# A change to a kernel

A Trainium2 kernel in raw Bass. Each change is traced through the code before it is run; then its result is given, and at the end why.

## The inputs

From the reference program:

~~~python
D_MODEL = 2048
BATCH = 1
SEQ = 256
DEPTH = 1
HYENA_WIDTH = 1024
HYENA_ORDER = 2
HYENA_EMB = 33
HYENA_FILTER_HIDDEN = 64
HYENA_FAST_DECAY = 0.3
HYENA_SLOW_DECAY = 1.5
HYENA_TARGET = 1e-2
MLSTM_WIDTH = 1024
MLSTM_HEADS = 4
MLSTM_HEAD_DIM = MLSTM_WIDTH // MLSTM_HEADS
MLSTM_CHUNK = 128
N_MLSTM_GATES = 4 * MLSTM_HEADS
SHORT_CONV = 3
SHORT_CONV_CH = 3 * HYENA_WIDTH + 2 * MLSTM_WIDTH
IN_COLS = SHORT_CONV_CH + 2 * MLSTM_WIDTH + N_MLSTM_GATES + 2 * D_MODEL
FFN_HIDDEN = -(-8 * D_MODEL // (3 * 256)) * 256
RMS_EPS = 1e-6
GLA_HEADS = 4
GLA_DK = D_MODEL // 16
GLA_DV = D_MODEL // 8
GLA_GATE_RANK = 16
GLA_GATE_TAU = 16.0
GLA_CHUNK = 64
CONV_WIDTH = 4
NSA_HEADS = 8
NSA_KV_HEADS = 2
NSA_GROUP = NSA_HEADS // NSA_KV_HEADS
NSA_HEAD_DIM = 128
CMP_BLOCK = 32
CMP_STRIDE = 16
CMP_HIDDEN = 128
SEL_BLOCK = 64
SEL_TOPK = 16
WINDOW = 512
Q_BLOCK = 128
D_FF = -(-8 * D_MODEL // (3 * 256)) * 256
EPS = 1e-6
NEG = -1e30
GLA_QK = GLA_HEADS * GLA_DK
def setup_inputs(seed=0):
    out = dict(first_inputs(seed))
    for name, value in second_inputs(seed + 1).items():
        if name != "x":
            out[name + "_2"] = value
    return out
def setup_inputs(seed=0):
    import zlib
    import numpy as np
    out = dict(_drawn_inputs(seed))
    spreads = {}
    factors = {'filt_freq1': 2.897,
     'attn_norm_g_2': 4.616,
     'gla_gate_w2_2': 3.555,
     'gla_gate_b_2': 171.818,
     'gla_norm_g_2': 6.566,
     'nsa_q_norm_g_2': 8.0,
     'nsa_kc_norm_g_2': 200.0,
     'nsa_ks_norm_g_2': 25.232,
     'nsa_kw_norm_g_2': 23.407,
     'cmp_k_pos_2': 8.0,
     'cmp_v_pos_2': 21.688,
     'ffn_norm_g_2': 13.413}
    for name, (base, spread) in spreads.items():
        noise = np.random.default_rng([zlib.crc32(name.encode()), seed]).standard_normal(out[name].shape)
        drawn = base * np.exp(spread * noise) if base else spread * noise
        out[name] = jnp.asarray(drawn.astype(out[name].dtype))
    for name, factor in factors.items():
        out[name] = (out[name] * factor).astype(out[name].dtype)
    return out
~~~

## The kernel

This version passes the check below. Parts that the changes do not touch are left out, as marked.

~~~python
from contextlib import ExitStack
import math
import numpy as np
import concourse.bass as bass
from concourse import mybir
F32 = mybir.dt.float32
F32R = mybir.dt.float32r
I32 = mybir.dt.int32
U8 = mybir.dt.uint8
U16 = mybir.dt.uint16
ALU = mybir.AluOpType
ACT = mybir.ActivationFunctionType
AX = mybir.AxisListType
T = 256
KB = 1024
NEG = -1.0e30
EPS = 1e-6
RU = 16
SU = 8
# ... lines 20 to 30 stand in the diff
    n = 0
    for name, k in (("norm1", 16), ("norm2", 16), ("normf", 16), ("attn", 16), ("ffn", 16),
                    ("cw0", 40), ("cw1", 40), ("cw2", 40), ("cb", 40), ("hb", 16),
                    ("gw0", 16), ("gw1", 16), ("gw2", 16), ("gw3", 16), ("gb", 4), ("gng", 2),
# ... lines 35 to 40 left out
class Signal:
    def __init__(self, sem):
        self.sem, self.n, self.at, self.counted = sem, 0, {}, None
    def restart(self):
        self.n, self.at, self.counted = 0, {}, self.at
    def mark(self, *steps):
        self.n += 1
        for s in steps:
            s = s if isinstance(s, tuple) else (s,)
            assert s not in self.at, s
            self.at[s] = self.n
        return self.sem, 1
    def done(self, *step):
        if self.counted is None:
            return self.sem, 1
        return self.sem, self.counted[step]
    def has(self, *step):
        return self.counted is not None and step in self.counted
# ... lines 59 to 79 left out
    def tiles(self, n):
        for k in range(n):
            yield k
            self.i += 1
            self.passed.update(self.marks.get(self.i, ()))
            self.due += self.rate
            while self.due >= 1.0:
                self.due -= 1.0
                next(self.side, None)
# ... lines 89 to 92 left out
def build(nc, A, out):
    with ExitStack() as ctx:
        def sem(name):
            return ctx.enter_context(nc.semaphore(name))
        wt, m, hy, ml, gl, ns = stages = [
            Stage(sem, n) for n in ("weights", "main", "hyena", "mlstm", "gla", "nsa")]
# ... lines 99 to 105 stand in the diff
        def at(name, shape, dt, off):
            return nc.alloc_sbuf_tensor_at(name, shape, dt, offset=off)
        def bump(name, shape, dt=F32):
            t = at(name, shape, dt, cur[0])
# ... lines 110 to 112 left out
        WH = bump("WH", [128, NSPL, SU * 128], F32R)
        WL = bump("WL", [128, NSPL, SU * 128], F32R)
        hn_off = cur[0]
        HNH = bump("HNH", [128, 16, T], F32R)
        HNL = bump("HNL", [128, 16, T], F32R)
        HNP = at("HNP", [128, 4, 8, T], U16, hn_off)
# ... lines 119 to 131 left out
        cur[0] = xt_off = (cur[0] + 511) // 512 * 512
        XT = bump("XT", [128, 16, T])
        X = at("X", [128, 2, 2048], F32, xt_off)
        arena = cur[0]
        limit = nc.sbuf_usable_end
        def ar(name, shape, kb, dt=F32):
# ... lines 138 to 143 stand in the diff
        def sb(turn):
            return PB[3 + turn % 5]
# ... lines 146 to 150 left out
        def f32(ap):
            return ap.bitcast(F32)
# ... lines 153 to 169 left out
        def flat(x):
            return x.rearrange("p a n -> p (a n)")
# ... lines 172 to 226 left out
        MXP = at("MXP", [128, 4, 8, T], U16, arena + 8 * KB)
        MXF = ar("MXF", [128, 16, T], 44)
# ... lines 229 to 240 stand in the diff
        ZP = at("ZP", [128, 2, 2, 512], U16, arena + 88 * KB)
        ZTP = at("ZTP", [128, 8, T], U16, arena + 40 * KB)
# ... lines 243 to 308 left out
        both_halves = order.index(("w_in2", 4))
        summed, wider = {}, set()
        for stage, name in ((1, "w_gu"), (3, "w_gu2")):
            for j in range(1, 11):
# ... lines 313 to 319 stand in the diff
            slots = NSPL + MORE if n in wider else NSPL
            if n in summed:
                splits += [((*summed[n], i), 16 * n + t, slots) for t, i in STARTS.items()]
            elif n - 1 not in summed and name != "w_cmp":
                splits += [((2 * n + half,), 16 * n + 8 * half, slots) for half in range(2)]
        slot, slot_before, first_in_slot, due, tile = {}, {}, {}, {}, 0
        held = [(-1, None)] * (NSPL + MORE)
        for s, (key, first, slots) in enumerate(splits):
            place = min(range(slots), key=lambda p: held[p][0])
            slot[key], slot_before[key] = place, held[place][1]
            if place >= NSPL and held[place][0] < s - 50:
                first_in_slot[key] = 1 if first < 16 * order.index(("w_gu2", 0)) else 3
            held[place] = s, key
            if s > 10:
                tile = max(tile, splits[s - slots + 1][1], first - 24 if slots == NSPL else 0)
# ... lines 335 to 344 left out
            return RAW[:, raw_place[n], :] if raw_place[n] < NRAW else RAWX[:, :]
# ... lines 346 to 354 stand in the diff
        half = SU * 128
        def source(key):
            if len(key) == 1:
                n, k = divmod(key[0], 2)
                return raw_at(n)[:, k * half:(k + 1) * half]
            gate, up = (raw_at(n) for n in pair_of(*key[:3]))
            x, k = {"b11": (gate, 0), "b21": (gate, 1), "b22": (up, 1), "t1": (up, 0), "t2": (up, 1), "t3": (gate, 0),
                    "t4": (gate, 1)}[BLOCKS[key[3]]]
            return x[:, k * half:(k + 1) * half]
        def low_of(key):
            raw, hi = source(key), wh(key)
            if key[0] // 2 != both_halves or len(key) > 1:
                return wl(key), raw, f32(hi)
            raw, hi = (x.rearrange("p (t s c) -> p t s c", s=2, c=64)[:, :, 1, :] for x in (raw, hi))
# ... lines 369 to 371 left out
        def low_half(*key):
            return (wt.pool if by_pool(key) else wt.dve).done("wl", *key)
        NT = {}
# ... lines 375 to 432 left out
        def sync(e):
            w = Walk()
            def raw(n):
# ... lines 436 to 441 left out
                elif p in summed:
# ... lines 443 to 449 stand in the diff
                    e.wait_ge(*low_half(2 * p))
                    e.wait_ge(*low_half(2 * p + 1))
                e.dma_start(raw_at(n), A[name][i]).then_inc(raw_landed[raw_place[n]], 16)
            def tiles(n):
                for k in w.tiles(n):
                    for n in raw_due.get(w.i, ()):
                        raw(n)
                    yield k
            def run(n):
                for _ in tiles(n):
                    pass
            def filter_loads(q):
# ... lines 462 to 464 left out
                e.dma_start(WIN[:, :, :, :], A["win"][qt]).then_inc(landed["win"], 16)
                if q:
                    e.wait_ge(*hy.dve.done("w3l", q - 1))
                e.dma_start(W3[:, :, :], A["filt_w3"][:, o, :, qt * 256:(qt + 1) * 256]).then_inc(landed["w3"], 16)
            def values_turned(blk):
# ... lines 470 to 472 left out
                e.dma_start(VPT[:, :, :, :, :].rearrange("p s k c n -> p (s k c) n"),
                            VP[:, :, :, :, :].rearrange("p s k c n -> p (s k c n)"),
                            transpose=True).then_inc(landed["values"], 16)
# ... lines 476 to 492 left out
            def mlstm():
                e.wait_ge(*hy.dve.done("end"))
                e.dma_start(MSK[:, :, :, :], A["mmask"]).then_inc(landed["mmask"], 16)
                e.dma_start(SEL[:, :, :], A["sel4"]).then_inc(landed["sel4"], 16)
                yield from idle(49)
            def first_half(n):
                e.dma_start(RAW[:, n, 0:half], A["w_in_a"][n][:, 0:half]).then_inc(landed[f"first{2 * n}"], 16)
# ... lines 500 to 533 left out
            def projected_turned(g):
                for h in range(2):
                    e.wait_ge(*m.act.done("pr planes", g, h))
                    e.dma_start(PRT[:, :, h * 128:h * 128 + 128], PRP[:, h, :, :].rearrange("p s n -> p (s n)"),
                                transpose=True).then_inc(landed["projected"], 16)
# ... lines 539 to 548 left out
            for g in range(4):
                e.dma_start(X[:, :, columns(g)], A["x"][:, :, columns(g)]).then_inc(landed[f"xx{g}"], 16)
            def turned_by_dma(dst, planes, *name):
                if by_dma.index(name):
                    e.wait_ge(*turn_before(*name))
                for h in range(2):
                    e.wait_ge(*m.act.done("planes", *name, h))
                    e.dma_start(dst[:, :, h * 128:h * 128 + 128], planes[:, h, :, :].rearrange("p s n -> p (s n)"),
                                transpose=True).then_inc(landed["planes"], 16)
# ... lines 558 to 569 stand in the diff
                for k in tiles(96):
                    if g and k == 4:
# ... lines 572 to 581 left out
            for g in range(4):
                if g >= 2:
# ... lines 584 to 589 stand in the diff
                    if g == 0 and k == 60:
                        e.wait_ge(*turn_landed("z", 1, 10))
                        gains(0)
                        gains(1)
                    if g and k == 36:
                        if g == 1:
                            e.wait_ge(*wt.pe.done("nt", NT["gu1"] + 43))
                        turned_by_dma(HNP[:, g - 1, :, :], TMP, "hn", 2, g - 1)
            e.wait_ge(*wt.pe.done("nt", NT["dn1"] + 7))
            e.dma_start(LM4[:, :, :], A["lmask"]).then_inc(landed["lmask"], 16)
            e.dma_start(RST[:, :], A["reset"]).then_inc(landed["reset"], 16)
            e.dma_start(GW2[:, :], A["gla_gate_w2"]).then_inc(landed["gw2"], 16)
            e.dma_start(AM[:, :], A["amask"]).then_inc(landed["amask"], 16)
            e.dma_start(POS[:, :, :], A["posT"]).then_inc(landed["pos"], 16)
            e.dma_start(CW2[:, :, :], A["cmp_w2"]).then_inc(landed["cw2"], 16)
            e.dma_start(SUM4[:, :], A["sum4"]).then_inc(landed["sum4"], 16)
            e.dma_start(CM[:, :, :, :], A["cmask"]).then_inc(landed["cmask"], 16)
            run(9 * 16)
            w.marks = second_marks(w.i)
            w.beside(second(w, other_levels(), other_outputs(), other_compression(), other_heads(w)), 1.3)
            for name, j, first, of in SECOND:
                run(of)
# ... lines 612 to 616 left out
                            e.wait_ge(*wt.pe.done("nt", NT["nq1"] + 1))
                        turned_by_dma(HNP[:, g - 1, :, :], XP, "hn", 3, g - 1)
# ... lines 619 to 624 stand in the diff
                for h in range(2):
                    e.wait_ge(*m.dve.done("x", "dn2", g, h))
                    e.dma_start(out[:, h, columns(g)], X[:, h, columns(g)]).then_inc(stored, 16)
            e.wait_ge(stored, 128)
        def tensor(e):
# ... lines 630 to 643 left out
            def ntile(o, hi, lo, ks, steps, ready=None, hooks={}):
                for n in w.tiles(len(ks)):
# ... lines 646 to 649 left out
                    last, end = n == len(ks) - 1, r == SU - 1
                    if ready:
                        ready(k)
                    if r == 0:
                        e.wait_ge(*low_half(u))
                    e.matmul(o, wh((u,))[:, c], hi[:, k, :], start=n == 0, stop=False)
                    t = e.matmul(o, wh((u,))[:, c], lo[:, k, :], start=False, stop=last)
                    if last or end:
                        t.then_inc(*wt.pe.mark(*(steps if last else ()), *([("unit", u)] if end else ())))
            def tile_row(nt, n=16, ready=None, hooks={}):
                main_free(nt)
                ntile(mb(nt)[:, 0:T], HNH, HNL, range(n), [("nt", nt)], ready, hooks)
# ... lines 662 to 664 left out
            def first_group(banks):
                ready = hn_ready(0)
                for n in w.tiles(64):
# ... lines 668 to 671 left out
                    for r in range(2):
# ... lines 673 to 676 left out
                        for h in range(2):
                            o, x = banks[h][:, 0:512], slice(h * 128, (h + 1) * 128)
                            if h == 0 and (r == 0 or u < 2):
                                e.wait_ge(*wt.act.done("wh", u, *([r] if u < 2 else [])))
# ... lines 681 to 688 left out
            def group(nt, hi, lo, K, ready=None, hooks={}, banks=None, part=None, in_turn=False):
                first, count = part or (0, 4 * K)
                for n in w.tiles(count):
# ... lines 692 to 695 left out
                    h, pair = divmod(q // 4, 2) if p == K // 4 - 1 or p == 0 and not in_turn else (q // 4 % 2, q // 8)
# ... lines 697 to 702 left out
                    for r in range(2):
# ... lines 704 to 706 left out
                        if h == 0 and r == 0:
                            e.wait_ge(*wt.act.done("wh", u))
                        e.matmul(o, hi[:, k, x], WH[:, s, c], start=k == 0, stop=False)
                        e.matmul(o, lo[:, k, x], WH[:, s, c], start=False, stop=False)
                        if h == 0 and r == 0:
                            e.wait_ge(*low_half(u))
                        t = e.matmul(o, hi[:, k, x], WL[:, s, c], start=False, stop=k == K - 1)
                    steps = ([("nt", nt + h)] if k == K - 1 else []) + ([("unit", u)] if h else [])
                    if steps:
                        t.then_inc(*wt.pe.mark(*steps))
            def summed_group(stage, j, gu):
                nt = NT[gu] + 4
                banks = {2: mb(nt), 3: mb(nt + 1), 4: mb(nt + 2), 1: PB[3], 5: PB[4], 6: PB[5], 7: PB[6], 8: PB[7]}
                def bank_free(q):
                    if j > 1:
                        e.wait_ge(*(m.act if q == 1 else m.dve).done("taken", stage, j - 1, q))
                    elif q in (2, 3, 4):
                        main_free(nt + q - 2)
                    else:
# ... lines 726 to 758 stand in the diff
                        if n % 4:
# ... lines 760 to 772 stand in the diff
                            t = e.matmul(banks[q][:, :], HNH[:, k, x], wl((u,))[:, c], start=False, stop=k == 15)
                        steps = ([("product", stage, j, q)] if k == 15 else []) + ([("unit", u)] if h else [])
                        if j == 10 and q == 8 and k == 15:
                            steps.append(("nt", nt + 39))
# ... lines 777 to 783 stand in the diff
                    for h in range(2):
# ... lines 785 to 791 left out
            def turn_x(stage, step, g):
                turn(("hn", stage), X, g, lambda h: e.wait_ge(*m.dve.done(*step, g, h)))
# ... lines 794 to 845 left out
            def hyena():
# ... lines 847 to 855 left out
                for blk in range(8):
# ... lines 857 to 870 left out
                    banks = [wide_bank("bu", blk, 0), wide_bank("bu", blk, 1)]
# ... lines 872 to 1025 left out
            def values(h):
# ... lines 1027 to 1188 left out
            for name, j, first, of in SECOND:
# ... lines 1190 to 1199 left out
                elif name == "cmp":
# ... lines 1201 to 1204 left out
                    for l in w.tiles(of):
                        l += first
                        p, r = divmod(w.i, RU)
                        if r == 0:
                            e.wait_ge(*raw_is_there(p))
# ... lines 1210 to 1230 left out
            ffn(3, "mn", "gu2", "dn2")
        def scalar(e):
            w = Walk()
            def high(*key):
                if key in ((2,), (4,)):
# ... lines 1236 to 1249 stand in the diff
                    for key in due.get(w.i, ()):
                        high(*key)
                    yield k
            def run(n):
                for _ in tiles(n):
                    pass
            def normed(stage, k, gain, x, scale=True):
                e.activation(HNH[:, k, :], x, ACT.Copy, scale=vec(gain, k)).then_inc(*m.act.mark(("hn", stage, k)))
            def filter_high(q):
                e.wait_ge(landed["w3"], 16 * (q + 1))
# ... lines 1260 to 1267 left out
            def values_split(blk):
                j = 2 * (blk % 4)
                if blk:
                    e.wait_ge(landed["values"], 16 * blk)
# ... lines 1272 to 1542 left out
            def projected(g, hs=range(2)):
# ... lines 1544 to 1579 left out
            def short_conv(g, k):
                at = {0: 17, 1: 9}.get(g, 6)
                if k in (at, at + 3):
                    projected_split(g, (k - at) // 3)
                at = {4: 39, 9: 39}.get(g, 42)
# ... lines 1585 to 1724 left out
            def ffn(stage, before, gain, gu, dn):
# ... lines 1726 to 1731 left out
                    joined(ZF[:, k:k + 2, :], ZTP, q, "z", stage, j)
# ... lines 1733 to 1740 stand in the diff
                        *m.act.mark(("hd", stage, j, 0), ("hd", stage, j, 1)))
                def sums_rounded():
                    e.wait_ge(*m.dve.done("sums made", stage))
                    e.activation(flat4(SAH[:, :, :, :]), flat4(SAF[:, :, :, :]), ACT.Copy).then_inc(
                        *m.act.mark(("sums", stage)))
                for k in tiles(64):
                    if k == 4 and stage == 1:
                        x_normed(stage, gain, 2)
                    if k == 18:
                        normed_turned(stage, gain, 3)
# ... lines 1751 to 1771 stand in the diff
                            hidden_joined(j - 1, (k - 74) // 8)
# ... lines 1773 to 1801 left out
            def evicted(name, nt, g=0, last=None):
                for h in range(2):
                    e.wait_ge(*wt.pe.done("nt", nt + h))
                    if last:
                        e.wait_ge(*m.pe.done(*last, 1))
# ... lines 1807 to 1948 left out
            ffn(3, "mn", "ffn", "gu2", "dn2")
        def vector(e):
            w = Walk()
            def low(*key):
                if by_pool(key):
                    return
                to, raw, hi = low_of(key)
                e.wait_ge(*wt.act.done("wh", *key))
# ... lines 1957 to 1970 stand in the diff
                    e.wait_ge(*wt.dve.done("sum", *s, 4))
                    e.tensor_tensor(b11, b22, b11, ALU.subtract).then_inc(*wt.dve.mark(("sum", *s, i)))
                if BLOCKS[i] == "t4":
                    e.wait_ge(*low_half(*s, 1))
                    e.wait_ge(*wt.dve.done("sum", *s, 4))
                    e.tensor_tensor(b21, b22, b21, ALU.add).then_inc(*wt.dve.mark(("sum", *s, i)))
            def tiles(n):
# ... lines 1978 to 1985 stand in the diff
                    pass
            def normed(stage, k, gain, x):
                e.wait_ge(*m.act.done("hn", stage, k))
                e.scalar_tensor_tensor(out=HNL[:, k, :], in0=x, scalar=vec(gain, k), in1=f32(HNH[:, k, :]),
# ... lines 1990 to 1994 left out
            def conv_outer(g, q):
# ... lines 1996 to 2001 left out
                for i, j in enumerate(js):
                    y = b[:, 256 * i:256 * i + 256]
                    e.scalar_tensor_tensor(out=y[:, 1:T], in0=TAP[:, 2 * q + i, 0:T - 1], scalar=vec("cw0", j),
                                           in1=y[:, 1:T], op0=ALU.mult, op1=ALU.add).then_inc(*m.dve.mark(("ct", j)))
                for i, j in enumerate(js):
                    y = b[:, 256 * i:256 * i + 256]
                    e.wait_ge(*m.dve.done("ct", j))
                    e.scalar_tensor_tensor(out=conv_to(j)[:, 0:T - 1], in0=TAP[:, 2 * q + i, 1:T], scalar=vec("cw2", j),
                                           in1=y[:, 0:T - 1], op0=ALU.mult, op1=ALU.add).then_inc(*m.dve.mark())
                    e.tensor_copy(conv_to(j)[:, T - 1:T], y[:, T - 1:T]).then_inc(
                        *m.dve.mark(("conv", j), *([frees("pr", g, q)] if i else [])))
            def filters(q):
                for c in range(2):
                    e.wait_ge(*hy.pe.done("fw", q, c))
                    if c == 0:
                        e.wait_ge(landed["win"], 16 * (q + 1))
# ... lines 2018 to 2146 left out
            def mlstm():
# ... lines 2148 to 2162 left out
                for i in range(2):
                    back = slice(None, None, -1) if i else slice(None)
# ... lines 2165 to 2171 left out
                for i in range(2):
                    back = slice(None, None, -1) if i else slice(None)
# ... lines 2174 to 2224 left out
                for h in range(4):
# ... lines 2226 to 2231 left out
                    for i in range(2):
                        for c in range(2):
                            last = i == 1 and c == 1
# ... lines 2235 to 2285 left out
            def levels():
# ... lines 2287 to 2294 left out
                def before(lv):
# ... lines 2296 to 2390 left out
            def values(h):
                e.wait_ge(*ns.act.done("mn", h))
                e.tensor_tensor(MNL[:, h, :], bank("values", h)[:, 0:T], f32(MNH[:, h, :]), ALU.subtract).then_inc(
                    *ns.dve.mark(("mn", h), frees("values", h)))
# ... lines 2395 to 2540 left out
            for g in range(1, 10):
                for k in tiles(64):
                    if g == 1 and k == 6:
                        token_rstd(0)
                    at = {1: 64, 5: 45}.get(g, 48)
# ... lines 2546 to 2609 left out
            def residual(name, g, hs=range(2)):
                for h in hs:
                    nt = NT[name] + 2 * g + h
                    e.wait_ge(*wt.pe.done("nt", nt))
                    e.tensor_tensor(X[:, h, columns(g)], mb(nt)[:, 0:512], X[:, h, columns(g)], ALU.add).then_inc(
# ... lines 2615 to 2627 left out
            for g in range(4):
# ... lines 2629 to 2634 left out
                for h in range(2):
# ... lines 2636 to 2641 left out
                    e.tensor_tensor(MIX[:, h, columns(g)], SIG[:, h, :], MIX[:, h, columns(g)], ALU.add).then_inc(
# ... lines 2643 to 2655 left out
            def ffn(stage, before, gain, gu, dn):
# ... lines 2657 to 2660 left out
                                    ALU.subtract).then_inc(*m.dve.mark(("hd", stage, j, 0), ("hd", stage, j, 1)))
                def row_sums():
# ... lines 2663 to 2674 stand in the diff
                    e.wait_ge(*m.dve.prev())
                    e.tensor_tensor(s3, s1, a11, ALU.subtract).then_inc(*m.dve.mark())
                    e.wait_ge(*m.dve.prev())
                    e.tensor_tensor(s0, s3, a12, ALU.add).then_inc(*m.dve.mark(("sums made", stage)))
                def row_sums_low():
                    e.wait_ge(*m.act.done("sums", stage))
# ... lines 2681 to 2703 stand in the diff
                def gate_summed(j, h):
                    nt, q = NT[gu] + 4, (2, 4)[h]
                    e.wait_ge(*wt.pe.done("product", stage, j, q))
                    e.wait_ge(*m.dve.done("taken", stage, j, 5))
                    e.tensor_tensor(SIG[:, h, :], SIG[:, h, :], mb(nt + q - 2)[:, 0:512], ALU.add).then_inc(
                        *m.dve.mark(("taken", stage, j, q), *([("free", nt + (39, 0, 38)[q - 2])] if j == 10 else [])))
                def up_summed(j):
                    nt = NT[gu] + 4
                    for h in range(2):
                        q = (3, 8)[h]
                        e.wait_ge(*wt.pe.done("product", stage, j, q))
                        e.tensor_tensor(UPS[:, h, :], UPS[:, h, :], (PB[7] if h else mb(nt + 1))[:, 0:512], ALU.add).then_inc(
# ... lines 2716 to 2722 left out
                for k in tiles(64):
# ... lines 2724 to 2731 left out
                        normed_turned(stage, gain, 3)
                    if k == 44:
# ... lines 2734 to 2742 stand in the diff
                    e.wait_ge(*m.act.done("silu", stage, 0, h))
                    e.scalar_tensor_tensor(out=SIG[:, h, :], in0=mb(nt)[:, 0:512], scalar=RTOK[:, h:h + 1],
                                           in1=SIG[:, h, :], op0=ALU.mult, op1=ALU.mult).then_inc(
                                               *m.dve.mark(("z", stage, 0, h), ("free", nt)))
                for j in range(1, 11):
                    for k in tiles(128):
                        products_summed(j, k)
                        if k in (114, 116):
                            gate_summed(j, (k - 114) // 2)
                        if j == 10 and k in (105, 113):
# ... lines 2753 to 2758 stand in the diff
                        if g == 0 and k == 96:
                            remainder(10)
                        if g and stage == 1 and k in (70, 74):
# ... lines 2762 to 2767 stand in the diff
                        for h in range(2):
                            e.wait_ge(*m.act.done("sq", 2, 0, g, h))
                            e.tensor_tensor(X[:, h, columns(g)], X[:, h, columns(g)], GNF[:, g % 2, :],
                                            ALU.mult).then_inc(*m.dve.mark(("xn", g, h)))
            ffn(1, "wo", "norm2", "gu1", "dn1")
            def conv_earlier(name, g, q):
                b, js = bank(name, g, q), [4 * g + 2 * q + i + (8 if name == "vg" else 0) for i in range(2)]
                e.wait_ge(*m.act.done("c4", js[1]))
                for tap in range(1, 4):
                    for i, j in enumerate(js):
# ... lines 2778 to 2780 left out
                        e.scalar_tensor_tensor(out=y[:, tap:T], in0=b[:, 256 * i:256 * i + T - tap],
                                               scalar=vec(f"gw{3 - tap}", j), in1=y[:, tap:T], op0=ALU.mult,
                                               op1=ALU.add).then_inc(*m.dve.mark(
                                                   ("c", j) if tap == 3 else ("tap", j, tap),
                                                   *([frees(name, g, q)] if tap == 3 and i else [])))
            e.wait_ge(landed["lmask"], 16)
            e.tensor_copy(LM[:, :, :], LM4[:, :, :]).then_inc(*m.dve.mark("lm"))
            for k in tiles(64):
# ... lines 2789 to 2795 left out
                if k == 44:
                    e.wait_ge(*m.act.done("sq", 2, 1, 3, 1))
                    e.tensor_reduce(MS[:, :, :], SSQ[:, :, :, :], AX.X, ALU.add).then_inc(*m.dve.mark(("ms", 2)))
# ... lines 2799 to 2838 left out
            def blocks(x):
# ... lines 2840 to 2844 left out
                for g in range(2):
                    win = bank("kc", 0, x)[:, 256 * g:256 * g + 256].rearrange("p (n l) -> p l n", l=16)
                    for half in range(2):
                        ls = slice(half * 16, (half + 1) * 16)
                        last = g == 1 and half == 1
# ... lines 2850 to 2917 left out
        def gpsimd(e):
            w = Walk()
            def low(*key):
                if not by_pool(key):
                    return
                to, raw, hi = low_of(key)
                e.wait_ge(*wt.act.done("wh", *key))
                e.tensor_tensor(to, raw, hi, ALU.subtract).then_inc(*wt.pool.mark(("wl", *key)))
            def tiles(n):
                for k in w.tiles(n):
                    if w.i == 49:
                        low(9)
                    for key in due.get(w.i - 1, ()):
                        low(*key)
                    yield k
            def run(n):
                for _ in tiles(n):
                    pass
# ... lines 2936 to 3027 left out
            run(16 * 8)
            run(22 * 64)
            run(16 * 44)
# ... lines 3031 to 3033 left out
        for stage in stages:
# ... lines 3035 to 3037 left out
        block.scalar(scalar)
# ... lines 3039 to 3044 stand in the diff
        for d in range(4):
            yield 8 * j + d
            yield 8 * j + 4 + d
def tiles(w, kt=None):
    K, N = w.shape
    t = w.reshape(K // 128, 128, N // 128, 128).transpose(2, 0, 1, 3)
    return t.reshape(-1, 128, 128)
def units(t):
    return np.ascontiguousarray(t.reshape(-1, RU, 128, 128).transpose(0, 2, 1, 3)).reshape(-1, 128, RU * 128)
def groups(*ws):
    parts = []
    for w in ws:
        K, N = w.shape
# ... lines 3058 to 3063 left out
def consts():
# ... lines 3065 to 3069 left out
    C, S = np.cos(ang), np.sin(ang)
# ... lines 3071 to 3081 left out
    win = np.exp((-tl * np.abs(d)[None, :]).astype(f)).astype(np.float32)
# ... lines 3083 to 3119 left out
    c["sum4"] = np.tile(np.eye(32, dtype=np.float32), (4, 1))
# ... lines 3121 to 3206 left out
~~~

## The check

Each version is built for the chip and then run in the instruction-level simulator with its race detector on. The run must end, and the outputs must be finite and agree with the reference within bounds. A version can fail by a data race, a semaphore race, a deadlock, NaN or inf, wrong values, a read of memory that it has not written, or a refusal by the build. The simulator fills memory that was never written with NaN and refuses most reads of bytes that still belong to an earlier tile.

## Change 1, to the kernel above

~~~diff
--- before.py
+++ after.py
@@ -20,11 +20,9 @@
 NRAW = 3
 NSPL = 4
 MORE = 3
-BLOCKS = ("b11", "b21", "b22", "t1", "t2", "t3", "t4")
-BANK_OF = (1, 2, 3, 5, 6, 7, 4)
-SUMMED = (1,)
-FIRST_PLAIN = 0
-SUM_BEHIND = {0: 3, 2: 4, 3: 5, 4: 6}
+BLOCKS = ("b11", "b21", "t1", "b22", "t2", "t3", "t4")
+BANK_OF = (1, 2, 5, 3, 6, 7, 4)
+SUM_BEHIND = {0: (2,), 3: (4, 5), 4: (6,)}
 STARTS = {(32 * i + 6) // 7: i for i in range(7)}
 VECS = {}
 def vec_layout():
@@ -99,7 +97,7 @@
         raw_landed = [sem(f"raw_landed{i}") for i in range(NRAW + 1)]
         landed = {n: sem(f"{n}_landed") for n in (
             "vec", "x0", "x1", "x2", "x3", "x4", "x5", "x6", "x7", "x8", "raw0", "raw1", "first2", "first4", "norm1", "xtok0", "xtok1", "wg", "xx0", "xx1", "xx2", "xx3", "gain0", "gain1", "ident", "df", "dg", "zt", "fw1", "fw2",
-            "win", "w3", "mmask", "sel4", "lmask", "reset", "gw2", "planes", "projected", "values", "amask", "pos", "cw2", "cmask", "sum4")}
+            "win", "w3", "mmask", "sel4", "lmask", "reset", "gw2", "planes", "projected", "values", "amask", "pos", "cw2", "cmask", "sum4", "x away", "x back")}
         stored = sem("stored")
         base = (nc.sbuf_base + 511) // 512 * 512
         cur = [base]
@@ -138,6 +136,7 @@
             off = arena + int(kb * KB)
             assert off + int(np.prod(shape[1:])) * 4 <= limit, name
             return at(name, shape, dt, off)
+        AWAY = nc.dram_tensor("away", (128, 2, 2048), F32).ap()
         PB = [nc.alloc_psum_tensor(f"PB{i}", [128, 512], F32) for i in range(8)]
         def mb(nt):
             return PB[nt % 3]
@@ -229,12 +228,11 @@
         XP = at("XP", [128, 2, 2, 512], U16, arena + 60 * KB)
         HDH = ar("HDH", [128, 44, T], 0, F32R)
         HDL = ar("HDL", [128, 44, T], 44, F32R)
-        SAH = ar("SAH", [128, 4, 2, 128], 0, F32R)
-        SAL = ar("SAL", [128, 4, 2, 128], 4, F32R)
-        SAF = ar("SAF", [128, 4, 2, 128], 4)
-        HNS = ar("HNS", [128, 4, T], 8)
-        WHX = ar("WHX", [128, MORE, SU * 128], 8, F32R)
-        WLX = ar("WLX", [128, MORE, SU * 128], 20, F32R)
+        SAH = ar("SAH", [128, 4, 6, 128], 0, F32R)
+        SAL = ar("SAL", [128, 4, 6, 128], 12, F32R)
+        SAF = ar("SAF", [128, 4, 6, 128], 12)
+        HNS = ar("HNS", [128, 12, T], 64)
+        WX = [at(f"WX{i}", [128, 2, SU * 128], F32R, (arena + 24 * KB, xt_off, xt_off + 8 * KB)[i]) for i in range(MORE)]
         RAWX = ar("RAWX", [128, RU * 128], 32)
         UPS = ar("UPS", [128, 2, 512], 88)
         GNF = ar("GNF", [128, 2, 512], 88)
@@ -313,7 +311,7 @@
                 for d in range(4):
                     n = order.index((name, 8 * j + d))
                     wider.update((n, n + 1))
-                    if d in SUMMED:
+                    if d in steps_summed(j):
                         summed[n] = stage, j, d
         splits = []
         for n, (name, i) in enumerate(order):
@@ -346,9 +344,9 @@
         def raw_is_there(n):
             return raw_landed[raw_place[n]], 16 * raw_count[n]
         def wh(key):
-            return WH[:, slot[key], :] if slot[key] < NSPL else WHX[:, slot[key] - NSPL, :]
+            return WH[:, slot[key], :] if slot[key] < NSPL else WX[slot[key] - NSPL][:, 0, :]
         def wl(key):
-            return WL[:, slot[key], :] if slot[key] < NSPL else WLX[:, slot[key] - NSPL, :]
+            return WL[:, slot[key], :] if slot[key] < NSPL else WX[slot[key] - NSPL][:, 1, :]
         def pair_of(stage, j, d):
             n = order.index(({1: "w_gu", 3: "w_gu2"}[stage], 8 * j + d))
             return n, n + 1
@@ -443,7 +441,7 @@
                     e.wait_ge(*low_half(*summed[p], 5))
                     e.wait_ge(*low_half(*summed[p], 6))
                 elif p - 1 in summed:
-                    e.wait_ge(*low_half(*summed[p - 1], 3))
+                    e.wait_ge(*low_half(*summed[p - 1], 2))
                     e.wait_ge(*low_half(*summed[p - 1], 4))
                     e.wait_ge(*wt.dve.done("sum", *summed[p - 1], 6))
                 elif p >= 0:
@@ -558,12 +556,19 @@
             def gate_up(stage, before):
                 for j in range(11):
                     for k in tiles(128):
+                        if j == 0 and k == 50:
+                            for h in range(2):
+                                e.wait_ge(*m.dve.done("x", before, 3, h))
+                            e.dma_start(AWAY[:, :, :], X[:, :, :]).then_inc(landed["x away"], 16)
                         if j and k == 36:
                             if j == 1:
                                 e.wait_ge(*wt.pe.done("nt", NT[before] + 7))
                             else:
                                 e.wait_ge(*m.act.done("joined", "z", stage, j - 2, 1))
                             turned_by_dma(ZTP, ZP, "z", stage, j - 1)
+            def x_back(stage):
+                e.wait_ge(*wt.pe.done("nt", NT[{1: "gu1", 3: "gu2"}[stage]] + 43))
+                e.dma_start(X[:, :, :], AWAY[:, :, :]).then_inc(landed["x back"], 16)
             def gains(g):
                 e.dma_start(GNF[:, g % 2, :], A["normf"][:, columns(g)]).then_inc(landed[f"gain{g % 2}"], 16)
             for g in range(4):
@@ -584,6 +589,8 @@
                     e.wait_ge(*m.dve.done("xn", g - 2, 1))
                     gains(g)
                 for k in tiles(4 * 44):
+                    if g == 0 and k == 12:
+                        x_back(1)
                     if g == 0 and k == 28:
                         e.wait_ge(*m.act.done("joined", "z", 1, 9, 1))
                         turned_by_dma(ZTP, ZP, "z", 1, 10)
@@ -619,6 +626,8 @@
             gate_up(3, "mn")
             for g in range(4):
                 for k in tiles(4 * 44):
+                    if g == 0 and k == 12:
+                        x_back(3)
                     if g == 0 and k == 28:
                         e.wait_ge(*m.act.done("joined", "z", 3, 9, 1))
                         turned_by_dma(ZTP, ZP, "z", 3, 10)
@@ -726,33 +735,38 @@
                         for turn in range(w.turn - 4, w.turn + 1):
                             side_free(turn + 5)
                 def left(i, d, r):
-                    k = 2 * SUMMED.index(d) + r
+                    k = 2 * d + r
                     if BLOCKS[i] in ("b11", "b21", "t4"):
                         k, x = 4 * d + r + (2 if i else 0), slice(128, 256) if i == 6 else slice(0, 128)
                         return HNH[:, k, x], HNL[:, k, x]
                     c = {"b22": 0, "t1": 1, "t3": 2, "t2": 3}[BLOCKS[i]]
                     return SAH[:, c, k, :], SAL[:, c, k, :]
+                last, begun = steps_summed(j)[-1], set()
+                def first(q):
+                    if q in begun:
+                        return False
+                    bank_free(q)
+                    begun.add(q)
+                    return True
                 def seven(d):
                     for n in w.tiles(32):
                         if n not in STARTS:
                             continue
                         i = STARTS[n]
                         key, q = (stage, j, d, i), BANK_OF[i]
-                        if q in (1, 5, 6, 7):
-                            bank_free(q)
+                        start = first(q)
                         if j == 1 and i == 2:
                             e.wait_ge(*m.act.done("sums", stage))
                             e.wait_ge(*m.dve.done("sums", stage))
                         e.wait_ge(*wt.act.done("wh", *key))
                         for r in range(2):
                             (hi, lo), c = left(i, d, r), slice(r * 512, (r + 1) * 512)
-                            e.matmul(banks[q][:, :], hi, wh(key)[:, c], start=r == 0 and q in (1, 5, 6, 7),
-                                     stop=False)
+                            e.matmul(banks[q][:, :], hi, wh(key)[:, c], start=start and r == 0, stop=False)
                             e.matmul(banks[q][:, :], lo, wh(key)[:, c], start=False, stop=False)
                             if r == 0:
                                 e.wait_ge(*low_half(*key))
                             t = e.matmul(banks[q][:, :], hi, wl(key)[:, c], start=False,
-                                         stop=r == 1 and q in (1, 5, 6, 7))
+                                         stop=d == last and r == 1 and q in (1, 5, 6, 7))
                         t.then_inc(*wt.pe.mark(("unit", *key)))
                 def plain(d):
                     for n in w.tiles(32):
@@ -760,13 +774,12 @@
                             continue
                         up, pair, h = n // 16, n // 8 % 2, n // 4 % 2
                         u, q, x = (w.i - n % 8) // SU, ((2, 4), (3, 8))[up][h], slice(h * 128, (h + 1) * 128)
-                        if d == FIRST_PLAIN and pair == 0:
-                            bank_free(q)
+                        start = first(q)
                         if h == 0:
                             e.wait_ge(*wt.act.done("wh", u))
                         for r in range(2):
                             k, c = 4 * d + 2 * pair + r, slice(r * 512, (r + 1) * 512)
-                            e.matmul(banks[q][:, :], HNH[:, k, x], wh((u,))[:, c], start=k == 4 * FIRST_PLAIN, stop=False)
+                            e.matmul(banks[q][:, :], HNH[:, k, x], wh((u,))[:, c], start=start and r == 0, stop=False)
                             e.matmul(banks[q][:, :], HNL[:, k, x], wh((u,))[:, c], start=False, stop=False)
                             if h == 0 and r == 0:
                                 e.wait_ge(*low_half(u))
@@ -777,7 +790,7 @@
                         if steps:
                             t.then_inc(*wt.pe.mark(*steps))
                 for d in range(4):
-                    (seven if d in SUMMED else plain)(d)
+                    (seven if d in steps_summed(j) else plain)(d)
             def turn(name, src, g, wait):
                 for q in range(2):
                     b = wide_bank(*name, g, q)
@@ -1236,14 +1249,15 @@
                     e.wait_ge(landed[f"first{key[0]}"], 16)
                 elif len(key) == 1:
                     e.wait_ge(*raw_is_there(key[0] // 2))
-                elif key[3] < 3:
-                    e.wait_ge(*raw_is_there(pair_of(*key[:3])[key[3] // 2]))
+                elif BLOCKS[key[3]][0] == "b":
+                    e.wait_ge(*raw_is_there(pair_of(*key[:3])[BLOCKS[key[3]] == "b22"]))
                 else:
                     e.wait_ge(*wt.dve.done("sum", *key))
                 if slot_before[key]:
                     e.wait_ge(*wt.pe.done("unit", *slot_before[key]))
                 if key in first_in_slot:
                     e.wait_ge(*m.dve.done("sums", first_in_slot[key]))
+                    e.wait_ge(landed["x away"], 16 * (first_in_slot[key] + 1) // 2)
                 e.activation(wh(key), source(key), ACT.Copy).then_inc(*wt.act.mark(("wh", *key)))
             def tiles(n):
                 for k in w.tiles(n):
@@ -1733,8 +1747,8 @@
                 def rounded(j):
                     e.wait_ge(*m.act.done("joined", "z", stage, j, 1))
                     if j == 0:
-                        e.wait_ge(*wt.pe.done("unit", stage, 10, SUMMED[-1], 6))
-                    if j == 2:
+                        e.wait_ge(*wt.pe.done("unit", stage, 10, steps_summed(10)[-1], 6))
+                    if j == 6:
                         e.wait_ge(*wt.pe.done("product", stage, 10, 8))
                     k = 4 * j
                     e.activation(flat(HDH[:, k:k + 4, :]), flat(ZF[:, k:k + 4, :]), ACT.Copy).then_inc(
@@ -1751,21 +1765,22 @@
                         token_squares(stage, ("x", before), 3)
                     if k == 40:
                         token_root(stage)
-                    if k == 54:
-                        sums_rounded()
                 for h in range(2):
                     nt = NT[gu] + h
                     e.wait_ge(*wt.pe.done("nt", nt))
                     e.wait_ge(*m.dve.done("rstd", stage))
                     e.activation(SIG[:, h, :], mb(nt)[:, 0:512], ACT.Silu, scale=RTOK[:, h:h + 1]).then_inc(
                         *m.act.mark(("silu", stage, 0, h), ("free", nt)))
-                run(64)
+                for k in tiles(64):
+                    if k == 6:
+                        sums_rounded()
                 for j in range(1, 11):
+                    last = steps_summed(j)[-1]
                     for k in tiles(128):
                         if k == 16:
                             hidden_split(j - 1)
-                        if k == 50:
-                            e.wait_ge(*wt.pe.done("unit", stage, j, SUMMED[-1], 0))
+                        if k == 32 * last + 18:
+                            e.wait_ge(*wt.pe.done("unit", stage, j, last, 0))
                             e.wait_ge(*m.act.done("planes", "z", stage, j - 1, 1))
                             e.activation(SIG[:, 0, :], PB[3][:, :], ACT.Copy).then_inc(*m.act.mark(("taken", stage, j, 1)))
                         if k in (74, 82):
@@ -1957,14 +1972,14 @@
                 e.tensor_tensor(to, raw, hi, ALU.subtract).then_inc(*wt.dve.mark(("wl", *key)))
             def weight_sum(stage, j, d, i):
                 s = stage, j, d
-                b11, b21, b22, b12 = (source((*s, b)) for b in range(4))
+                b11, b21, b12, b22 = (source((*s, b)) for b in range(4))
                 if BLOCKS[i] == "t1":
                     for n in pair_of(*s):
                         e.wait_ge(*raw_is_there(n))
                     e.tensor_tensor(b12, b11, b12, ALU.add).then_inc(*wt.dve.mark(("sum", *s, i)))
                 if BLOCKS[i] == "t2":
-                    e.wait_ge(*low_half(*s, 2))
-                    e.wait_ge(*wt.dve.done("sum", *s, 3))
+                    e.wait_ge(*low_half(*s, 3))
+                    e.wait_ge(*wt.dve.done("sum", *s, 2))
                     e.tensor_tensor(b22, b12, b22, ALU.add).then_inc(*wt.dve.mark(("sum", *s, i)))
                 if BLOCKS[i] == "t3":
                     e.wait_ge(*low_half(*s, 0))
@@ -1978,8 +1993,8 @@
                 for k in w.tiles(n):
                     for key in due.get(w.i - 1, ()):
                         low(*key)
-                        if len(key) > 1 and key[3] in SUM_BEHIND:
-                            weight_sum(*key[:3], SUM_BEHIND[key[3]])
+                        for i in SUM_BEHIND.get(key[3], ()) if len(key) > 1 else ():
+                            weight_sum(*key[:3], i)
                     yield k
             def run(n):
                 for _ in tiles(n):
@@ -2663,12 +2678,12 @@
                     e.wait_ge(*wt.pe.done("nt", NT[before] + 7))
                     e.wait_ge(*m.act.done("hn", stage, 11))
                     e.wait_ge(*m.dve.done("hn", stage, 11))
-                    k = 4 * SUMMED[0]
-                    y, z = flat(HNH[:, k:k + 4, :]), flat(HNL[:, k:k + 4, :])
-                    e.tensor_tensor(flat(HNS[:, :, :]), f32(y), f32(z), ALU.add).then_inc(*m.dve.mark())
-                    x = HNS[:, :, :].rearrange("p (s r) n -> p s r n", s=2)
-                    a11, a12, a21, a22 = (x[:, s, :, 128 * h:128 * h + 128] for h in range(2) for s in range(2))
-                    s0, s1, s2, s3 = (SAF[:, c, :, :] for c in range(4))
+                    for k in (0, 4, 8):
+                        x, y, z = (flat(v[:, k:k + 4, :]) for v in (HNS, HNH, HNL))
+                        e.tensor_tensor(x, f32(y), f32(z), ALU.add).then_inc(*m.dve.mark())
+                    x = HNS[:, :, :].rearrange("p (d s r) n -> p d s r n", d=3, s=2)
+                    a11, a12, a21, a22 = (x[:, :, s, :, 128 * h:128 * h + 128] for h in range(2) for s in range(2))
+                    s0, s1, s2, s3 = (SAF[:, c, :, :].rearrange("p (d r) n -> p d r n", d=3) for c in range(4))
                     e.wait_ge(*m.dve.prev())
                     e.tensor_tensor(s1, a21, a22, ALU.subtract).then_inc(*m.dve.mark())
                     e.tensor_tensor(s2, a11, a21, ALU.subtract).then_inc(*m.dve.mark())
@@ -2681,23 +2696,24 @@
                     x, y, z = (flat4(v[:, :, :, :]) for v in (SAL, SAF, SAH))
                     e.tensor_tensor(x, y, f32(z), ALU.subtract).then_inc(*m.dve.mark(("sums", stage)))
                 def products_summed(j, k):
-                    b = {5: PB[4], 6: PB[5], 7: PB[6]}
-                    if k == 64:
+                    b, last = {5: PB[4], 6: PB[5], 7: PB[6]}, steps_summed(j)[-1]
+                    k -= 32 * last
+                    if k == 32:
                         e.wait_ge(*m.act.done("taken", stage, j, 1))
-                        e.wait_ge(*wt.pe.done("unit", stage, j, SUMMED[-1], 4))
+                        e.wait_ge(*wt.pe.done("unit", stage, j, last, 4))
                         e.tensor_tensor(SIG[:, 1, :], SIG[:, 0, :], b[6][:, :], ALU.add).then_inc(
                             *m.dve.mark(("taken", stage, j, 6)))
-                    if k == 68:
+                    if k == 36:
                         e.wait_ge(*turn_landed("z", stage, j - 1))
                         e.wait_ge(*m.dve.done("taken", stage, j, 6))
                         e.tensor_tensor(UPS[:, 0, :], b[5][:, :], SIG[:, 1, :], ALU.subtract).then_inc(
                             *m.dve.mark(("u2", stage, j)))
-                    if k == 72:
-                        e.wait_ge(*wt.pe.done("unit", stage, j, SUMMED[-1], 5))
+                    if k == 40:
+                        e.wait_ge(*wt.pe.done("unit", stage, j, last, 5))
                         e.wait_ge(*m.dve.done("u2", stage, j))
                         e.tensor_tensor(SIG[:, 1, :], SIG[:, 1, :], b[7][:, :], ALU.add).then_inc(
                             *m.dve.mark(("taken", stage, j, 7)))
-                    if k == 76:
+                    if k == 44:
                         e.wait_ge(*m.dve.done("taken", stage, j, 7))
                         e.tensor_tensor(UPS[:, 1, :], b[5][:, :], SIG[:, 1, :], ALU.subtract).then_inc(
                             *m.dve.mark(("taken", stage, j, 5)))
@@ -2734,9 +2750,9 @@
                         token_rstd(stage)
                     if k == 48:
                         row_sums()
-                    if k == 60:
+                for k in tiles(64):
+                    if k == 11:
                         row_sums_low()
-                run(64)
                 for h in range(2):
                     nt = NT[gu] + 2 + h
                     e.wait_ge(*wt.pe.done("nt", nt))
@@ -2753,6 +2769,8 @@
                             remainder((k - 105) // 8)
                     up_summed(j)
                 for g in range(4):
+                    if g == 0:
+                        x_back = landed["x back"], 16 * (stage + 1) // 2
                     for k in tiles(4 * 44):
                         if g == 0 and k % 16 == 7 and k < 128:
                             remainder(k // 16 + 2)
@@ -2762,6 +2780,7 @@
                             x_joined(2, g - 1, (k - 70) // 4)
                         if g and stage == 1 and k == 88:
                             x_remainder(2, "attn", g - 1)
+                    e.wait_ge(*x_back)
                     residual(dn, g)
                     if stage == 1:
                         e.wait_ge(landed[f"gain{g % 2}"], 16 * (g // 2 + 1))
@@ -3039,6 +3058,8 @@
         block.vector(vector)
         block.gpsimd(gpsimd)
         block.sync(sync)
+def steps_summed(j):
+    return (1,) if j % 2 else (0, 2)
 def gate_up_order():
     yield from range(8)
     for j in range(1, 11):
~~~

### Trace

1. The hunks in order.
- Constants: `BLOCKS` becomes b11,b21,t1,b22,t2,t3,t4; `BANK_OF` is permuted; `SUMMED` and `FIRST_PLAIN` go; `SUM_BEHIND` holds tuples.
- Semaphores "x away" and "x back", and DRAM tensor `AWAY`.
- `SAH/SAL/SAF` grow to 12 KiB, `HNS` moves to 64 KiB, `WX` replaces `WHX/WLX`; two of the `WX` lie on X.
- Split list, `wh`, `wl` and raw release waits.
- Sync: the X save and `x_back`.
- PE: `left`, `first(q)`, start and stop flags.
- ACT: raw waits, the "x away" wait, `rounded`, the place of `sums_rounded`, the take of bank 1.
- DVE: `weight_sum`, the loop over sums, `row_sums`, `products_summed`, the "x back" wait.
- `steps_summed(j)`: (1,) for odd j, (0,2) for even j.

2. Arena map. `SAH` is 4*6*128*4 = 12288 bytes, so 0-12 KiB; `SAL` and `SAF` share 12-24; `WX[0]` is 2*1024*4 = 8 KiB at 24-32; `RAWX` is 32-40; `ZTP` 40-44; `MXF` 44-60; `XP` 60-64; `HNS` is 12*256*4 = 12 KiB at 64-76. `WX[1]` and `WX[2]` cover all 16 KiB of X. The printed maximum, 92 KiB, is unchanged. Any other tenant of 64-76 is declared in lines left out; `row_sums` still waits for `NT[before] + 7`.

3. Block renumbering. b11→1, b21→2, t1→5, b22→3, t2→6, t3→7, t4→4: each name keeps its bank. `source` goes by name. In `weight_sum` the unpack is b11,b21,b12,b22 over indices 0-3, and `source` maps t1 to up half 0 (b12) and b22 to up half 1. This is consistent. ACT picks raw by `BLOCKS[key[3]] == "b22"`, index 1, the up unit.

4. Can an in-place sum destroy a block too early? t1 (sum 2) writes b12 from b11. t2 writes b22 after `low_half(*s, 3)` and sum 2. t3 overwrites b11 after `low_half(*s, 0)` and sum 4. t4 overwrites b21 after `low_half(*s, 1)` and sum 4. `SUM_BEHIND[3] = (4, 5)` issues t2 before t3. Every low half waits "wh", so the high half was read too, whether Pool or DVE makes the low one. Raw release of the up unit waits low 2, low 4 and sum 6, which cover t1, t2 and the last read of b22. The gate unit waits 5 and 6, still t3 and t4. Closed.

5. Does the split chain deadlock? ACT high(2) waits sum 2, issued by DVE after low(0). High(4) and high(5) wait sums 4 and 5, issued behind low(3). High(6) waits sum 6, behind low(4). Each dependency is on a lower key, so there is no cycle. The conditional expression in the `for` reads `key[3]` only when `len(key) > 1`.

6. PSUM, j=1: d=0 plain opens 2, 4, 3, 8; d=1 seven opens 1, 5, 6, 7. In j=2, d=0 seven opens 1, 2, 5, 3, 6, 7, 4; plain d=1 opens only 8. j=10 follows j=2. `start=start and r == 0` starts each bank once per j, which fits the Trainium skill's PSUM page: a start clears a whole bank's bits, and later matmuls accumulate. For even j, d=2 accumulates on banks 1, 5, 6, 7, and stop falls at `d == last`. Banks 2, 3, 4, 8 end at k=15, since d=3 is always plain.

7. Who empties the banks? For odd j ACT takes bank 1 at k=50, DVE banks 6, 5 and 7 at 64-76. For even j ACT is at 82, DVE at 96, 100, 104, 108. Step 2's units run in tiles 64-96, and the waits name `last`, 0, 4 and 5: b11, t2, t3. Bank 5 (t1) precedes t2 in PE order, and matmuls complete in order by the TensorE page. `gate_summed` at 114 needs "taken" 5 from 108. For j+1, `bank_free(3)` waits on `up_summed(j)`, which needs only PE tiles of j. No cycle.

8. Row sums. Steps 0, 1, 2 need k = 0..11; the waits for "hn" 11 cover that. `HNS` splits as (d s r) = 3*2*2, k = 4d+2s+r; `SAF` index 2d+r equals `left`'s `2 * d + r`, at most 5. The operands have three free dims (d, r, n) beside the partition; the Trainium skill's scalar-operands page gives `s3s3d3_tt` as 3-D patterns, and the SBUF page counts channels separately, so they fit. `prev()` stands after the three adds. `SAL` on `SAF` is elementwise in place. PE's wait at `i == 2` now precedes t1, the first reader of `SAH`.

9. Were the moved sums made too late, so that ACT blocks on itself? ACT rounds at tile 70, DVE makes the low part at 75. The first wide key has first tile 128 and `splits[s - 6][1]` = 80. ACT waits on "sums" no earlier than tile 80, after its own tile 70; DVE at 75 needs only that and earlier keys. Closed by the `splits[s - slots + 1][1]` bound.

10. Is X overwritten while read? Sync saves it after both `("x", before, 3, h)`. ACT's first write to each extra slot waits "sums" and "x away" at 16*(1+1)//2 = 16, then 16*4//2 = 32, the full completion counts. DVE's `normed_turned(stage, gain, 3)` precedes `row_sums` and needs "hn" 12-15, made from the turned X, so PE's reads are over. `token_squares` is earlier on ACT, and DVE's `token_rstd` waits for it ahead of the "sums" that ACT then waits for. Low writes to `WX` wait on "wh".

11. Is X restored safely? `x_back` waits for `NT[gu] + 43`, marked on the last product (j=10, q=8, k=15), so every reader of `WX` is done, and the slots' writers came before PE. AWAY was landed before ACT filled those slots, hence before this read. Down-projection keys use slots 0-3 only. DVE waits "x back" at 16, then 32, before `residual`. The second save of AWAY waits on an X produced after the first restore landed. Sync's stop at k=12 waits on PE tiles whose weights were issued already. No cycle.

12. HDH reuse. `rounded(0)` to `rounded(5)` write 0-24 KiB, after unit (10, 2, 6), the last reader of `SAH/SAL`. `rounded(6)` starts at 24 KiB, `WX[0]`, after product (10, 8). The constants match the new map. That unit ends at PE tile 96, and its keys are split far earlier. The call tile of `rounded(0)` is left out; DVE's first remainder at 105 fits.

13. Small points. `nc.dram_tensor("away", ...)` has no `kind`; nothing printed says it is refused. The definitions of `by_pool` and `raw_place` are left out. More summed steps add some rounding, but the hi/lo products stay.

14. Weighing. No printed line gives a fault. The riskiest new access is the weights written over X, closed by the "x away" and "sums" waits, and undone by `x_back` behind `NT[gu] + 43`. What remains is an unseen tenant of 64-76 KiB, an unseen index rule in `by_pool`, and the builder's view of the DRAM tensor. The forecast is a pass.

Verdict before the run: it passes the check (chance of passing: 79 in 100).

### Result

The version passed the check. It also gave the right result on a Trainium2 chip.

## Why change 1 passed

A near version failed with a data race:

~~~text
RaceCondition: Single-core race (core 0)
WRITE(RAWX_135) without proper synchronization with prior op READ(HNS_131) which is DVE instruction #581, but this WRITE is only synchronized with DVE instructions through #575. The current op is SDMA packets on HWDGE queue of SP (qSPDynamicHW) engines 0,1,2,3,4,5,6,7,8,9,10,11,12,13,14,15 (#211 on engine 0).
Prior Instruction I-20120 : DVE TensorTensor out=[dt.float32@SAF_130_set+1536:[[3072, 128], [1, 768]]] in=[dt.float32@HNS_131_set:[[3072, 128], [1024, 3], [256, 2], [1, 128]], dt.float32@HNS_131_set+128:[[3072, 128], [1024, 3], [256, 2], [1, 128]]] op=AluOpType.subtract  update:S[main_dve]++1
[cut]
~~~

From that version to this one:

~~~diff
--- before.py
+++ after.py
@@ -232,5 +232,5 @@
         SAL = ar("SAL", [128, 4, 6, 128], 12, F32R)
         SAF = ar("SAF", [128, 4, 6, 128], 12)
-        HNS = ar("HNS", [128, 12, T], 24)
+        HNS = ar("HNS", [128, 12, T], 64)
         WX = [at(f"WX{i}", [128, 2, SU * 128], F32R, (arena + 24 * KB, xt_off, xt_off + 8 * KB)[i]) for i in range(MORE)]
         RAWX = ar("RAWX", [128, RU * 128], 32)
~~~

The place that could break is the scratch buffer for the row sums. `HNS` now has 12 rows of 256 fp32, 12 KiB, and `row_sums` reads it through several DVE subtractions.

The near version had it at 24 KiB, so it covered 24-36. `RAWX = ar("RAWX", [128, RU * 128], 32)` covers 32-40, so the two shared 32-36, which holds rows 8-11, the third summed step.

I-20120 is `e.tensor_tensor(s2, a11, a21, ALU.subtract)`. Its output begins at element 1536 of `SAF`, plane 2 of 768, and its inputs begin at 0 and 128 of `HNS`. The SP load into `RAWX` was ordered only with DVE through #575, and this read is #581. The printed waits before a raw load concern the low halves and sums of earlier weights; none shown names the row sums.

The first 8 KiB, over `WX[0]`, have a guard of their own: ACT waits `m.dve.done("sums", ...)` before the first write to an extra slot. `RAWX` has no such printed wait.

With `HNS = ar("HNS", [128, 12, T], 64)` the buffer covers 64-76, clear of `RAWX`. `HDL` covers 44-88, but its new values are written by later DVE work, behind the wait in `row_sums_low` for ACT's "sums", which itself follows "sums made", and `row_sums` first waits for `NT[before] + 7`. The old kernel's 4 KiB `HNS` at 8 lay under `WHX`, behind the "sums" wait, clear of `RAWX`. The rule comes from the message and the code's offsets.

The trace in hindsight. The forecast was right. Step 2 decided the point by placing `HNS` at 64-76 and `RAWX` at 32-40, but it never named a raw load against the row-sum reads as the hazard that this placement removes.

Step 2 is false in "Any other tenant of 64-76 is declared in lines left out": the printed `HDL` has 44 rows of 1 KiB from 44, so 44-88, and covers that range. Step 14 repeats this as "an unseen tenant of 64-76 KiB".

Step 12 is false in calling unit (10, 2, 6) "the last reader of `SAH/SAL`". Block 6 is t4, and `left` gives it `HNH` and `HNL`. The last reader is unit (10, 2, 5), t3. The wait on unit 6 still covers it, since PE runs t3 before t4.

Steps 12 and 13 rested partly on left-out lines. The pass settles, for the build, that the DRAM tensor without `kind` is accepted, and for the simulator's runs that `by_pool` did no damage. The chip run also gave the right result.

To carry over. When a scratch buffer in a hand-placed arena grows or moves, add up its byte range and, for each buffer it overlaps, the DMA-loaded ones too, find the wait that orders that buffer's next write after the last scratch read. A guard on one neighbour, here "sums" for `WX[0]`, says nothing of the next, here `RAWX`.
